# A change to a kernel

A Trainium2 kernel in raw Bass. Each change is traced through the code before it is run; then its result is given, and at the end why.

## The inputs

From the reference program:

~~~python
D_MODEL = 1024
BATCH = 1
SEQ = 256
DEPTH = 1
DEC_BATCH = 8
DEC_SEQ = 8
PAST_LEN = 2048
PAGE_SIZE = 128
N_META = 16
HEAD_DIM = 64
A_WIDTH = D_MODEL // 2
A_HEADS = A_WIDTH // HEAD_DIM
B_WIDTH = D_MODEL // 2
B_HEADS = B_WIDTH // HEAD_DIM
W_LORA = 64
A_LORA = 64
G_LORA = 128
A_PROJ = 3 * A_WIDTH + W_LORA + A_LORA + G_LORA
B_PROJ = 3 * B_WIDTH + B_HEADS
P_TOTAL = A_PROJ + B_PROJ + 2 * D_MODEL
N_GROUPS = 4
EXP_PER_GROUP = 8
N_EXPERTS = N_GROUPS * EXP_PER_GROUP
TOP_K_IN_GROUP = 2
EXPERT_FF = D_MODEL // 4
Q_BLOCK = 128
RMS_EPS = 1e-6
GN_EPS = 64e-5
NEG_INF = -1e30
kernel_name = 'rwkv7_fox_gated_hier_moe_step'
~~~

The reference program's inputs, by name, type and shape:

~~~text
x_prompt: float32 [1, 256, 1024]
x_sample: float32 [8, 8, 1024]
cache_k: float32 [1, 160, 128, 8, 64]
cache_v: float32 [1, 160, 128, 8, 64]
cache_logf: float32 [1, 160, 128, 8]
state_rwkv: float32 [1, 8, 8, 64, 64]
state_shift: float32 [1, 8, 1792]
page_table: int32 [8, 16]
meta_tokens: float32 [16, 1024]
ln1_w: float32 [1, 1024]
w_in: float32 [1, 1024, 5384]
rwkv_mu: float32 [1, 1792]
rwkv_w0: float32 [1, 512]
rwkv_w2: float32 [1, 64, 512]
rwkv_a0: float32 [1, 512]
rwkv_a2: float32 [1, 64, 512]
rwkv_g2: float32 [1, 128, 512]
rwkv_k_k: float32 [1, 512]
rwkv_k_a: float32 [1, 512]
rwkv_r_k: float32 [1, 8, 64]
rwkv_lnx_w: float32 [1, 512]
rwkv_lnx_b: float32 [1, 512]
fox_q_norm: float32 [1, 64]
fox_k_norm: float32 [1, 64]
fox_f_bias: float32 [1, 8]
proj_a: float32 [1, 512, 1024]
proj_b: float32 [1, 512, 1024]
w_out: float32 [1, 1024, 1024]
ln2_w: float32 [1, 1024]
router_grp: float32 [1, 1024, 4]
router_exp: float32 [1, 1024, 32]
exp_w1: float32 [1, 32, 1024, 256]
exp_w3: float32 [1, 32, 1024, 256]
exp_w2: float32 [1, 32, 256, 1024]
ln_f: float32 [1024]
~~~

## The kernel

This version passes the check below. Parts that the changes do not touch are left out, as marked.

~~~python
import math
import concourse.bass as bass
from concourse import mybir
from contextlib import ExitStack
DM, SEQ, NMETA, HD = 1024, 256, 16, 64
DB, DS = 8, 8
PAGE, NPAGES = 128, 16
AW = BW = DM // 2
NH = AW // HD
NPAIR = NH // 2
LORA, GL = 64, 128
AP_ = 3 * AW + 2 * LORA + GL
NG, EPG, FF = 4, 8, 256
NE = NG * EPG
LP = NMETA + SEQ
NS = DB * DS
T = LP + NS
P = 128
KT = DM // P
ROWS = [P, P, T - 2 * P]
NT = len(ROWS)
ATILES = AP_ // P
ZC = 1 + LP + DB * (1 + DS)
TW = NT * P
# ... lines 25 to 28 left out
RMS_EPS, GN_EPS, NEG = 1e-6, 64e-5, -1e30
SLOTS, SLOT = 8, 2048
CAP = 32
QE = P // CAP
NQD = NE // QE
MAXOV = 2 * (T - NMETA) // (CAP + 1)
MU, W0, A0, KK, KA, RK, LNW, LNB = (0, ATILES, ATILES + 4, ATILES + 8, ATILES + 12, ATILES + 16,
# ... lines 36 to 39 left out
        self.eng, self.sem, self.n, self.at = eng, sem, 0, 0
# ... lines 41 to 47 left out
class Space:
    def __init__(self, tensor, lo, hi):
        self.t, self.at, self.hi = tensor, lo, hi
    def __call__(self, *shape, parts=P):
        n = math.prod(shape)
        assert self.at + n <= self.hi, (self.at, n, self.hi)
        v = self.t[0:parts, self.at:self.at + n]
        self.at += n
        if len(shape) > 1:
            names = [f"d{i}" for i in range(len(shape))]
            v = v.rearrange(f"p ({' '.join(names)}) -> p {' '.join(names)}",
                            **{a: s for a, s in zip(names[1:], shape[1:])})
        return v
# ... lines 61 to 63 left out
def build(nc, A, O):
    f32, i32 = mybir.dt.float32, mybir.dt.int32
    ALU, ACT, AX = mybir.AluOpType, mybir.ActivationFunctionType, mybir.AxisListType
    add, sub, mult, vmax, vmin = ALU.add, ALU.subtract, ALU.mult, ALU.max, ALU.min
    ctx = ExitStack()
    sems = {}
    def S(name):
        if name not in sems:
            sems[name] = nc.alloc_semaphore(name=name)
        return sems[name]
# ... lines 74 to 77 left out
    with ctx:
        NF = 53000
        arena = ctx.enter_context(nc.sbuf_tensor("arena", [P, NF], f32))
        pt_row = ctx.enter_context(nc.sbuf_tensor("pt_row", [1, DB * NPAGES], i32))
        pt_col = ctx.enter_context(nc.sbuf_tensor("pt_col", [P, 1], i32))
        bank = [ctx.enter_context(nc.psum_tensor(f"bank{i}", [P, 512], f32)) for i in range(8)]
        slot = [arena[:, i * SLOT:(i + 1) * SLOT] for i in range(SLOTS)]
        full = [S(f"slot_full{i}") for i in range(SLOTS + 7)]
        keep = Space(arena, SLOTS * SLOT, NF)
        ident = keep(P)
        ones = keep(P)
        headones = keep(P)
        tri_tok = keep(P)
        n_st, n_ts, m_si = (keep(NT, CH) for _ in range(3))
# ... lines 92 to 98 stand in the diff
        obT = keep(NPAIR, T)
        q_all = keep(DB, NPAIR, 2 * DS)
        knT = keep(NPAIR, NS)
        newmask = keep(DB, NH, DS, parts=DS)
        base = keep.at
# ... lines 104 to 109 left out
        za = sp1(ATILES, ZC)
# ... lines 111 to 137 left out
        def page_numbers(sp, s, b):
            return [sp.value_load(pt_row[0:1, bass.ds(b * NPAGES + 4 * (s % 4) + n, 1)], min_val=0,
                                  max_val=A["ck"].shape[0] - 1) for n in range(4)]
        def load_pages(sp, s, pages):
            src = A["ck"] if s < 4 else A["cv"]
# ... lines 143 to 158 stand in the diff
                sp.dma_start(xt[0:NMETA, 0, :], A["meta"]).then_inc(S("x_in0"), 16)
                sp.dma_start(xt[NMETA:P, 0, :], A["xp"][0:P - NMETA, :]).then_inc(S("x_in0"), 16)
                sp.dma_start(xt[:, 1, :], A["xp"][P - NMETA:2 * P - NMETA, :]).then_inc(S("x_in1"), 16)
                sp.dma_start(xt[0:NMETA, 2, :], A["xp"][2 * P - NMETA:SEQ, :]).then_inc(S("x_in2"), 16)
                sp.dma_start(xt[NMETA:ROWS[2], 2, :], A["xs"]).then_inc(S("x_in2"), 16)
                sp.dma_start(lnb, ln_row[0, :].partition_broadcast(P)).then_inc(S("ln_in"), 16)
                for c, pair in enumerate(zslots):
                    for half, s in enumerate(pair):
                        sp.dma_start(slot[s], A["w_zb"][c, half]).then_inc(full[s], 16)
                for c, s in enumerate(aslots):
# ... lines 169 to 179 stand in the diff
                def mask(ap, pattern, op, fill, basev, cmul):
                    ch(nc.gpsimd.affine_select(out=ap, in_=ap, compare_op=op, fill=fill, base=basev,
                                               pattern=pattern, channel_multiplier=cmul))
                ch(nc.gpsimd.memset(ident, 0.0))
                mask(ident, [[-1, P]], ALU.not_equal, 1.0, 0, 1)
# ... lines 185 to 216 left out
                ch(nc.gpsimd.memset(tri_tok, 1.0))
                mask(tri_tok, [[1, P]], ALU.is_gt, 0.0, 0, -1)
# ... lines 219 to 224 stand in the diff
                pool.sem_inc(S("masks_ready"), 1)
                pool.wait_ge(S("lf_ready"), 1)
                out = S("out_done")
                for dst, dst_s, src in ((O["lf_p"], O["lf_s"], lf),):
                    nc.gpsimd.dma_start(dst[0:P, :], src[:, 0, :]).then_inc(out, 16)
                    nc.gpsimd.dma_start(dst[P:2 * P, :], src[:, 1, :]).then_inc(out, 16)
                    nc.gpsimd.dma_start(dst[2 * P:LP, :], src[0:NMETA, 2, :]).then_inc(out, 16)
                    nc.gpsimd.dma_start(dst_s, src[NMETA:ROWS[2], 2, :]).then_inc(out, 16)
                pool.wait_ge(S("cn_ready"), 1)
                nc.gpsimd.dma_start(A["cn_dram"], cn_tm[NMETA:ROWS[2], :]).then_inc(S("cn_out"), 16)
                pool.wait_ge(S("cn_out"), 16)
                nc.gpsimd.dma_start(cn8, A["cn_dram"].rearrange("(b t) h -> t b h", t=DS)).then_inc(S("cn_in"), 16)
# ... lines 237 to 386 left out
            def _(dve):
# ... lines 388 to 458 left out
                for e in range(2):
                    src = qkT[e * HD:(e + 1) * HD, 0:4, LP:T].rearrange("p g (b t) -> p b g t", b=DB)
# ... lines 461 to 481 left out
            def _(sp):
                pass
# ... lines 484 to 578 left out
        sp3 = Space(arena, base + ATILES * ZC, NF)
        low = Space(arena, base, base + ATILES * ZC)
        gate = sp3(NPAIR, T)
        bonus = sp3(NPAIR, T)
        ar = sp3(5, NPAIR, TW)
# ... lines 584 to 589 stand in the diff
        lora = sp3(2, AW)
        reset = bonus[:, 0, :]
        f4 = lambda a: a.rearrange("p g t -> p (g t)")
        dv = diff.rearrange("p j t -> p (j t)")
        tmp, pex, pin = (dv[:, i * NPAIR * T:(i + 1) * NPAIR * T].rearrange("p (g t) -> p g t", g=NPAIR)
                         for i in range(3))
        AL, BE, KA_, RH, VV = range(5)
# ... lines 597 to 696 stand in the diff
                    ch(nc.vector.scalar_tensor_tensor(out=pex[:, g, :], in0=ar[:, RH, g, 0:T],
# ... lines 698 to 715 stand in the diff
                dve.wait_ge(S("pex_ready"), 1)
                ch(nc.vector.tensor_tensor(arT(AL), kkr, pex, mult))
# ... lines 718 to 757 left out
        with nc.Block("rwkv_pairs") as block:
            @block.sync
            def _(sp):
                for g in range(NPAIR):
                    for b in range(DB):
                        sp.dma_start(stin[hs[b % 2], g, b // 2, :].rearrange("p (h k) -> p h k", h=2),
                                     A["state"][b, 2 * g:2 * g + 2].rearrange("h v k -> v h k"))\
                            .then_inc(S(f"w_state{g}"), 16)
                for g in range(NPAIR):
                    sp.wait_ge(S("w_so_sb"), g + 1)
                    for b in range(DB):
# ... lines 769 to 774 stand in the diff
                                 soutp[hs[g % 2], g // 2, :].rearrange("p (h k) -> p h k", h=2)).then_inc(S("w_out"), 16)
                sp.wait_ge(S("w_out"), 16 * (NPAIR * DB + NPAIR))
# ... lines 777 to 801 left out
            def _(pe):
# ... lines 803 to 807 left out
                def prepare(g):
# ... lines 809 to 816 left out
                    b0 = 2 + 2 * (g % 2)
# ... lines 818 to 935 left out
                for c in range(NCH):
# ... lines 937 to 946 left out
                    for src, val, first in ((ke_tm, v_tm, True), (be_tm, um, False)):
                        if not first:
                            pe.wait_ge(S("w_um"), c + 1)
                        for g in range(NPAIR):
                            for h in range(2):
                                mm = mm_(bank[0][hs[h], g * P + h * HD:g * P + h * HD + HD], src[r, g, j, hs[h]],
# ... lines 953 to 959 stand in the diff
                            for i in range(4):
# ... lines 961 to 973 left out
            def _(act):
                cp = lambda out, in_, **k: nc.scalar.activation(out, in_, ACT.Copy, **k)
# ... lines 976 to 990 left out
                for n in (2, 3, 4):
                    for g in range(NPAIR):
                        act.wait_ge(S("w_lx"), NPAIR * (n - 1) + g + 1)
                        act.wait_ge(S("w_ly"), NPAIR * (n - 1) + g + 1)
                        cp(nn[:, g].rearrange("p h j c -> p (h j c)"), bank[2 * g][:, 0:192]).then_inc(S("w_lx_sb"), 1)
                for g in range(NPAIR):
                    act.wait_ge(S("w_s0T"), g + 1)
                    cp(s0c[:, g].rearrange("p b v -> p (b v)"), bank[2 * g][:, :]).then_inc(S("w_s0_sb"), 1)
                wv = wt.rearrange("p g j (i c) -> p (g j) i c", i=4)
                act.wait_ge(S("w_wt"), 1)
                for i in (2, 3):
                    cp(wv[:, :, i, :], bank[i][:, 0:384].rearrange("p (a c) -> p a c", c=CH)).then_inc(S("w_wt_sb"), 1)
                for g in range(NPAIR):
                    act.wait_ge(S("w_x"), g + 1)
                    cp(um[:, g], b3(4 + g)).then_inc(S("w_x_sb"), 1)
                for g in range(NPAIR):
                    act.wait_ge(S("w_os"), g + 1)
# ... lines 1008 to 1013 stand in the diff
                act.wait_ge(S("w_sp_ps"), 1)
                cp(soutp.rearrange("p q t -> p (q t)"), bank[4][:, 0:2 * P]).then_inc(S("w_sp_sb"), 1)
# ... lines 1016 to 1097 left out
        oo = low(NPAIR, T)
        osq = low(NPAIR, T)
# ... lines 1100 to 1119 left out
        pTn = sp5(NH * DS, parts=DS)
        vnew = sp5(2, BW, parts=DS)
# ... lines 1122 to 1131 stand in the diff
                ch(nc.gpsimd.affine_select(out=tri_key, in_=tri_key, compare_op=ALU.is_gt, fill=0.0, base=0,
                                           pattern=[[-1, P]], channel_multiplier=1))
                ch(nc.gpsimd.affine_select(out=after, in_=tri_key, compare_op=ALU.is_ge, fill=0.0, base=NPAGES - 1,
# ... lines 1135 to 1143 left out
            @block.tensor
            def _(pe):
# ... lines 1146 to 1162 stand in the diff
                for g in range(NPAIR):
                    dve.wait_ge(S("om_ps"), g + 1)
# ... lines 1165 to 1185 stand in the diff
        cache_fills = [kneed(DB - 1, m) for m in range(4)] + [first_fill[4 + m] + 64 for m in range(4)]
        def page_load(eng, dst, src, page, sem):
# ... lines 1188 to 1193 stand in the diff
                for b in range(1, DB):
                    for m in range(4):
                        pages = [sp.value_load(pt_row[0:1, b * NPAGES + 4 * m + n:b * NPAGES + 4 * m + n + 1])
                                 for n in range(4)]
# ... lines 1198 to 1203 stand in the diff
                for n in range(4, SLOTS):
                    sp.wait_ge(S("pv_ps"), 4 * (DB - 1) + n - 3)
                    sp.dma_start(slot[n], merge_load(n)).then_inc(full[n], 16)
# ... lines 1207 to 1317 left out
            def _(act):
# ... lines 1319 to 1332 left out
                for b in range(DB):
# ... lines 1334 to 1336 left out
                    for i in range(5):
                        src, dst = ((bank[i][:, :].rearrange("p (n k) -> p n k", k=32), pp[:, :, 32 * i:32 * i + 32])
# ... lines 1339 to 1348 left out
            def _(dve):
# ... lines 1350 to 1356 left out
                def turn_bias(b):
                    src = bass.AP(rsuf.tensor, rsuf.offset + b * NPAGES * NH, [rsuf.ap[0], [NH, NPAGES], [1, 32]])
# ... lines 1359 to 1413 left out
        retire()
# ... lines 1415 to 1426 stand in the diff
                sp.dma_start(xt6[0:NMETA, 0, :], A["meta"]).then_inc(S("xr_in"), 16)
                sp.dma_start(xt6[NMETA:P, 0, :], A["xp"][0:P - NMETA, :]).then_inc(S("xr_in"), 16)
# ... lines 1429 to 1473 stand in the diff
                                                  w[:, k % 2, half * 512:(half + 1) * 512],
                                                  start=(k == 0), stop=(k == KT - 1))
                            if k == KT - 1:
# ... lines 1477 to 1490 stand in the diff
                    pool.wait_ge(S("tg_sb"), 2 * d + 2)
                    nc.gpsimd.tensor_tensor(mT[:, d, :], tga[:, d % 2, :], tgb[:, d % 2, :], add)\
                        .then_inc(S("m_ready"), 1)
# ... lines 1494 to 1506 stand in the diff
                    for half in range(2):
                        c = slice(half * 512, (half + 1) * 512)
                        dve.wait_ge(S("ho_ps"), 2 * i + half + 1)
                        nc.vector.tensor_tensor(h2[0:r, i, c], bank[2 * i + half][0:r, :], xt6[0:r, i, c], add)
# ... lines 1511 to 1536 left out
            def _(sp):
                sp.dma_start(lnb2, ln_row[1, :].partition_broadcast(P)).then_inc(S("ln2_in"), 16)
                sp.dma_start(wr, A["w_r"]).then_inc(S("wr_in"), 16)
                for part in (1, 2):
                    for j in range(QE):
                        expert_load(sp, 0, part, j)
            @block.gpsimd
            def _(pool):
                ch = Chain(pool, S("route_pool"))
                for i in range(8):
                    ch(nc.gpsimd.memset(desc[:, i:i + 1], float(EPG - i)))
                ch(nc.gpsimd.iota(iot, pattern=[[1, P]], base=0, channel_multiplier=0,
                                  allow_small_or_imprecise_dtypes=True))
                ch(nc.gpsimd.memset(one32, 1.0))
                ch(nc.gpsimd.memset(tokmask, 1.0))
                for pat, b, m in (([[P, NT]], -NMETA, 1), ([[-P, NT]], T - 1, -1)):
                    ch(nc.gpsimd.affine_select(out=tokmask, in_=tokmask, compare_op=ALU.is_ge, fill=0.0, base=b,
                                               pattern=pat, channel_multiplier=m))
                pool.sem_inc(S("rconst"), 1)
# ... lines 1556 to 1700 left out
        hT = sp9(2, P)
        yg = sp9(DM)
# ... lines 1703 to 1709 stand in the diff
        with nc.Block("moe") as block:
            @block.sync
            def _(sp):
                for q in range(1, NQD):
                    for part in range(3):
                        sp.wait_ge(S(used[part] if part < 2 else "y_ps"), q if part < 2 else 2 * q)
                        for j in range(QE):
                            expert_load(sp, q, part, j)
                    if q == OVQ - 1:
                        n_pass = sp.value_load(np_i[0:1, 0:1], min_val=1, max_val=MAXOV)
                        with sp.Fori(0, n_pass) as p:
                            e = sp.value_load(gop_i[0:1, bass.ds(p, 1)], min_val=0, max_val=NE - 1)
                            sp.wait_ge(S("o_free"), p + 1)
                            for part in range(3):
                                sp.dma_start(ow[part], A["w_exp"][bass.ds(e, 1), part]
                                             .rearrange("a p n -> (a p) n")).then_inc(ofull[part], 16)
            @block.tensor
            def _(pe):
# ... lines 1728 to 1741 left out
                def hidden(q):
# ... lines 1743 to 1745 left out
                    for k in range(KT):
                        part = k // 4
# ... lines 1748 to 1966 left out
            def _(sp):
                sp.dma_start(lnb2, ln_row[2, :].partition_broadcast(P)).then_inc(S("lnf_in"), 16)
                sp.wait_ge(S("y_ready"), 1)
                sp.dma_start(O["y_p"][0:P - NMETA, :], x2[NMETA:P, 0, :]).then_inc(S("y_out"), 16)
                sp.wait_ge(S("y_ready"), 2)
                sp.dma_start(O["y_p"][P - NMETA:2 * P - NMETA, :], x2[:, 1, :]).then_inc(S("y_out"), 16)
                sp.wait_ge(S("y_ready"), 3)
                sp.dma_start(O["y_p"][2 * P - NMETA:SEQ, :], x2[0:NMETA, 2, :]).then_inc(S("y_out"), 16)
                sp.dma_start(O["y_s"], x2[NMETA:ROWS[2], 2, :]).then_inc(S("y_out"), 16)
                sp.wait_ge(S("y_out"), 64)
            @block.scalar
            def _(act):
                for i, n in enumerate(ROWS):
                    nc.scalar.activation(jk[0:n, i, :], h2[0:n, i, :], ACT.Square,
                                         accum_out=ss[0:n, i:i + 1]).then_inc(S("ss3"), 1)
                act.wait_ge(S("ms3"), 1)
                nc.scalar.activation(rt, ms, ACT.Sqrt).then_inc(S("rt3"), 1)
            @block.vector
            def _(dve):
                ch = Chain(dve, S("final_dve"))
                dve.wait_ge(S("ss3"), 3)
                nc.vector.tensor_scalar(ms, ss, 1.0 / DM, RMS_EPS, mult, add).then_inc(S("ms3"), 1)
                dve.wait_ge(S("rt3"), 1)
                ch(nc.vector.reciprocal(rstd, rt))
                dve.wait_ge(S("lnf_in"), 16)
                for i, n in enumerate(ROWS):
                    nc.vector.scalar_tensor_tensor(out=x2[0:n, i, :], in0=h2[0:n, i, :], scalar=rstd[0:n, i:i + 1],
                                                   in1=lnb2[0:n, :], op0=mult, op1=mult).then_inc(S("y_ready"), 1)
def kernel(**inputs):
# ... lines 1996 to 2004 left out
    w_gate = w_in[:, g0:].reshape(KT, P, 2, DM // P, P).transpose(3, 1, 0, 2, 4)
    pa = x["proj_a"][0].reshape(4, P, DM // (2 * P), 2, P)
    pb = x["proj_b"][0].reshape(4, P, DM // (2 * P), 2, P)
    w_proj = _np.stack([pa, pb]).transpose(3, 2, 4, 0, 1, 5)
# ... lines 2009 to 2037 left out
    A, O, maps = {}, {}, {}
# ... lines 2039 to 2041 left out
        A[n] = nc.dram_tensor("in_" + n, a.shape, _mybir.dt.from_np(a.dtype), kind="ExternalInput").ap()
    for n, s in outs.items():
        O[n] = nc.dram_tensor("out_" + n, s, _mybir.dt.float32, kind="ExternalOutput").ap()
    A["cn_dram"] = nc.dram_tensor("cn_dram", (NS, NH), _mybir.dt.float32, kind="Internal").ap()
# ... lines 2046 to 2054 left out
~~~

## The check

Each version is built for the chip and then run in the instruction-level simulator with its race detector on. The run must end, and the outputs must be finite and agree with the reference within bounds. A version can fail by a data race, a semaphore race, a deadlock, NaN or inf, wrong values, a read of memory that it has not written, or a refusal by the build. The simulator fills memory that was never written with NaN and refuses most reads of bytes that still belong to an earlier tile. The race detector takes semaphore waits and drains, with what follows from them, as order. Queue order serves between TensorE's matmuls and transposes, except in the row-tile case below; on another engine it does not order a compute instruction's write after an earlier compute instruction's read, whatever the distance. It also counts as data races, when nothing orders them, two engines on one PSUM bank and 32-partition quadrant, reads included; two matmuls from different row tiles of one tiling mode into one bank and quadrant; and two Pool instructions in which different Q7 cores both read or both write the same 16 partitions, the cores being counted from each operand's start partition. A wait on an engine's compute instruction covers its earlier compute instructions. Most reads of SBUF or PSUM bytes last written under another tensor's name are refused, padding included.

## Change 1, to the kernel above

~~~diff
--- before.py
+++ after.py
@@ -92,7 +92,7 @@
         cm4 = keep(4)
         ident32 = keep(CH)
         prm = keep(NPRM)
-        lfb = keep(P)
+        half_bc = keep(P)
         small = keep(256)
         mark_x = keep.at
         xnT = keep(KT, T)
@@ -143,16 +143,26 @@
             for n in range(4):
                 sp.dma_start(slot[s][:, n * BW:(n + 1) * BW],
                              src[bass.ds(pages[n], 1)].rearrange("a p n -> (a p) n")).then_inc(full[s], 16)
+        gates_dram = nc.dram_tensor("gates_dram", (2 * (DM // P), P, T), f32, kind="Internal").ap()
+        NGT = 2 * (DM // P)
+        GT_PRE, GT_PAIRS = 10, 12
+        stage = [arena[:, NF - (2 - i) * T:NF - (1 - i) * T] for i in range(2)]
         def merge_load(n):
-            if n >= 12:
-                return A["w_out"][n - 12]
-            dd, part = divmod(n, 3)
-            return A["w_proj"][dd] if part == 2 else A["w_gate"][2 * dd + part]
+            return A["w_proj"][n] if n < 4 else A["w_out"][n - 4]
+        def gate_mm(pe, j, b, ks):
+            n, a = divmod(j, 2)
+            if a == 0 and ks[0] == 0:
+                pe.wait_ge(full[n], first_fill[n])
+            w = slot[n].rearrange("p (k a n) -> p k a n", k=KT, a=2)
+            for k in ks:
+                mm = nc.tensor.matmul(bank[b][:, 0:T], w[:, k, a, :], xnT[:, k, :], start=(k == 0), stop=(k == KT - 1))
+            return mm
         def expert_load(sp, q, part, j):
             s = QE * part + j
             sp.dma_start(wslot[s], A["w_exp"][QE * q + j, part]).then_inc(full[s], 16)
         zslots = [(0, 1), (2, 3), (4, 5)]
         aslots = [6, 7, 0, 1, 2, 3, 4]
+        first_fill = [16 * (2 + (s in aslots)) if s < 6 else 32 for s in range(SLOTS)]
         with nc.Block("proj") as block:
             @block.sync
             def _(sp):
@@ -169,11 +179,13 @@
                     if s < 6:
                         sp.wait_ge(S("zb_ps"), 3 * (s // 2) + 3)
                     sp.dma_start(slot[s], A["w_za"][c]).then_inc(full[s], 16)
+                for s in (5, 6, 7, 0, 1, 2, 3, 4):
+                    if s == 5:
+                        sp.wait_ge(S("zb_ps"), 9)
+                    else:
+                        sp.wait_ge(S("za_ps"), 2 * aslots.index(s) + 2)
+                    sp.dma_start(slot[s], A["w_gate"][s]).then_inc(full[s], 16)
                 sp.wait_ge(S("pt_in"), 32)
-                for s in (5, 6, 7, 0, 1, 2, 3, 4):
-                    if s != 5:
-                        sp.wait_ge(S("za_ps"), 2 * aslots.index(s) + 2)
-                    load_pages(sp, s, page_numbers(sp, s, 0))
             @block.gpsimd
             def _(pool):
                 ch = Chain(pool, S("pool_self"))
@@ -219,6 +231,9 @@
                 ch(nc.gpsimd.memset(headones, 0.0))
                 ch(nc.gpsimd.memset(headones[0:HD, 0:HD], 1.0))
                 ch(nc.gpsimd.memset(headones[HD:P, HD:P], 1.0))
+                ch(nc.gpsimd.memset(half_bc, 0.0))
+                for i in range(4):
+                    mask(half_bc.rearrange("p (e d) -> p e d", e=2), [[-16, 2], [0, HD]], ALU.not_equal, 1.0, -32 * i, 1)
                 ch(nc.gpsimd.memset(newmask, 0.0))
                 mask(newmask, [[0, DB], [0, NH], [1, DS]], ALU.is_ge, NEG, 0, -1)
                 ch(nc.gpsimd.memset(q_all, 0.0))
@@ -584,6 +599,7 @@
         pend = sp3(NPAIR, NCH + DB)
         mark3 = sp3.at
         diff = sp3(ATILES, ZC - 1)
+        DIFF = {12: 0, 13: 1, 4: 2, 5: 3, 6: 4, 7: 5, 0: 6, 1: 7, 2: 8, 3: 9, 8: 10, 9: 11, 10: 12, 11: 13}
         kraw, sg, av, cs = (sp3(NPAIR, T) for _ in range(4))
         kkr = sp3(NPAIR, T)
         z12, z13, thw, sgl = (sp3(T) for _ in range(4))
@@ -597,100 +613,171 @@
         arT = lambda i: ar[:, i, :, 0:T]
         def split(ap):
             return ap[:, 0:LP], ap[:, LP:T].rearrange("p (b t) -> p b t", b=DB)
+        strip = lambda g: slice(32 * g, 32 * g + 32)
+        head_cols = headones[:, 0:P:4]
+        kn8 = z13
         with nc.Block("rwkv_pre") as block:
             @block.sync
             def _(sp):
                 sp.dma_start(lora, A["lora"]).then_inc(S("lora_in"), 16)
+                for j in range(GT_PRE):
+                    sp.wait_ge(S("gt_sb"), j + 1)
+                    sp.dma_start(gates_dram[j], stage[j % 2]).then_inc(S(f"gt_out{j % 2}"), 16)
+                    if j % 2:
+                        s = j // 2
+                        load_pages(sp, s, page_numbers(sp, s, 0))
+                for i in range(2):
+                    sp.wait_ge(S(f"gt_out{i}"), 16 * (GT_PRE // 2))
             @block.gpsimd
             def _(pool):
                 ch = Chain(pool, S("pre_pool"))
-                nc.gpsimd.memset(ar, 0.0).then_inc(S("ar_zero"), 1)
                 ch(nc.gpsimd.memset(reset, 1.0))
                 ch(nc.gpsimd.memset(reset[:, 0:LP:CH], 0.0))
                 ch(nc.gpsimd.memset(reset[:, LP:T:DS], 0.0))
                 pool.sem_inc(S("reset_ready"), 1)
+                ch(nc.gpsimd.memset(ar.rearrange("p a g t -> p (a g) t")[:, :, T:TW], 0.0))
+                dv4 = diff[:, DIFF[8]:DIFF[8] + 4, :]
+                ch(nc.gpsimd.tensor_tensor(dv4, za[:, 8:12, 0:ZC - 1], za[:, 8:12, 1:ZC], sub))
+                for g in range(NPAIR):
+                    mu = prm[:, MU + 8 + g:MU + 9 + g]
+                    ch(nc.gpsimd.tensor_scalar(dv4[:, g, :], dv4[:, g, :], mu, None, mult))
+                    op, os_ = split(ar[:, VV, g, 0:T])
+                    ch(nc.gpsimd.tensor_tensor(op, dv4[:, g, 0:LP], za[:, 8 + g, 1:1 + LP], add))
+                    ch(nc.gpsimd.tensor_tensor(
+                        os_, dv4[:, g, LP:ZC - 1].rearrange("p (b t) -> p b t", t=DS + 1)[:, :, 1:],
+                        za[:, 8 + g, 1 + LP:ZC].rearrange("p (b t) -> p b t", t=DS + 1)[:, :, 1:], add))
+                pool.sem_inc(S("v_ready"), 1)
             @block.tensor
             def _(pe):
+                def gate_tile(j):
+                    if j >= 2:
+                        pe.wait_ge(S("gt_sb"), j - 1)
+                    gate_mm(pe, j, 6 + j % 2, range(KT)).then_inc(S("gt_ps"), 1)
+                gate_tile(0)
                 pe.wait_ge(S("lora_in"), 16)
                 pe.wait_ge(S("th_ready"), 1)
                 for g in range(NPAIR):
                     nc.tensor.matmul(bank[g][:, 0:T], lora[0:LORA, 0, g * P:(g + 1) * P], thw[0:LORA, :],
                                      start=True, stop=True).then_inc(S("w_ps"), 1)
                 for g in range(NPAIR):
-                    nc.tensor.matmul(bank[4 + g][:, 0:T], lora[LORA:P, 0, g * P:(g + 1) * P], z12[LORA:P, :],
+                    if g >= 2:
+                        pe.wait_ge(S("sg_sb"), g - 1)
+                    nc.tensor.matmul(bank[(4 + g) % 6][:, 0:T], lora[LORA:P, 0, g * P:(g + 1) * P], z12[LORA:P, :],
                                      start=True, stop=True).then_inc(S("a_ps"), 1)
+                gate_tile(1)
                 pe.wait_ge(S("sgl_ready"), 1)
-                pe.wait_ge(S("sg_sb"), 4)
-                for g in range(NPAIR):
-                    nc.tensor.matmul(bank[g][:, 0:T], lora[:, 1, g * P:(g + 1) * P], sgl,
+                for g in range(NPAIR):
+                    pe.wait_ge(S("sg_sb" if g < 2 else "a_sb"), 3 + g if g < 2 else g - 1)
+                    nc.tensor.matmul(bank[2 + g][:, 0:T], lora[:, 1, g * P:(g + 1) * P], sgl,
                                      start=True, stop=True).then_inc(S("g_ps"), 1)
+                pe.wait_ge(S("a_sb"), 3)
+                pe.wait_ge(S("kk_sq"), 1)
+                for g in range(NPAIR):
+                    mm = nc.tensor.matmul(bank[0][strip(g), 0:T], head_cols, tmp[:, g, :], start=True, stop=True)
+                mm.then_inc(S("kn_ps"), 1)
+                gate_tile(2)
+                gate_tile(3)
+                pe.wait_ge(S("kn_rc"), 1)
                 pe.wait_ge(S("a_sb"), 4)
-                pe.wait_ge(S("kk_sq"), 1)
-                for g in range(NPAIR):
-                    nc.tensor.matmul(bank[4 + g][:, 0:T], headones, tmp[:, g, :], start=True, stop=True)\
-                        .then_inc(S("kn_ps"), 1)
+                pe.wait_ge(S("gate_sb"), 3)
+                for g in range(NPAIR):
+                    nc.tensor.matmul(bank[1 + g][:, 0:T], half_bc[strip(g), :], kn8[strip(g), :], start=True, stop=True)\
+                        .then_inc(S("kb_ps"), 1)
+                gate_tile(4)
                 pe.wait_ge(S("rkk_ready"), 1)
                 pe.wait_ge(S("gate_sb"), 4)
                 for g in range(NPAIR):
-                    nc.tensor.matmul(bank[g][:, 0:T], headones, pex[:, g, :], start=True, stop=True)\
+                    if g >= 2:
+                        pe.wait_ge(S("kk_done"), g - 1)
+                    nc.tensor.matmul(bank[(5, 0, 1, 2)[g]][:, 0:T], headones, pex[:, g, :], start=True, stop=True)\
                         .then_inc(S("bon_ps"), 1)
+                for j in range(5, GT_PRE):
+                    gate_tile(j)
             @block.scalar
             def _(act):
+                def gate_out(j):
+                    act.wait_ge(S("gt_ps"), j + 1)
+                    if j >= 2:
+                        act.wait_ge(S(f"gt_out{j % 2}"), 16 * (j // 2))
+                    nc.scalar.activation(stage[j % 2], bank[6 + j % 2][:, 0:T], ACT.Copy).then_inc(S("gt_sb"), 1)
                 act.wait_ge(S("z12_ready"), 2)
                 nc.scalar.activation(thw[0:LORA, :], z12[0:LORA, :], ACT.Tanh).then_inc(S("th_ready"), 1)
                 nc.scalar.activation(sgl, z13, ACT.Sigmoid).then_inc(S("sgl_ready"), 1)
+                gate_out(0)
                 for g in range(NPAIR):
                     act.wait_ge(S("w_ps"), g + 1)
                     nc.scalar.activation(sg[:, g, :], bank[g][:, 0:T], ACT.Sigmoid, bias=prm[:, W0 + g:W0 + g + 1])\
                         .then_inc(S("sg_sb"), 1)
                 for g in range(NPAIR):
                     act.wait_ge(S("a_ps"), g + 1)
-                    nc.scalar.activation(av[:, g, :], bank[4 + g][:, 0:T], ACT.Sigmoid,
+                    nc.scalar.activation(av[:, g, :], bank[(4 + g) % 6][:, 0:T], ACT.Sigmoid,
                                          bias=prm[:, A0 + g:A0 + g + 1]).then_inc(S("a_sb"), 1)
-                act.wait_ge(S("kkr_ready"), 1)
-                nc.scalar.activation(tmp, kkr, ACT.Square).then_inc(S("kk_sq"), 1)
+                act.wait_ge(S("k_ready"), 1)
+                for g in range(NPAIR):
+                    mm = nc.scalar.activation(tmp[:, g, :], kraw[:, g, :], ACT.Square, scale=prm[:, KK + g:KK + g + 1])
+                mm.then_inc(S("kk_sq"), 1)
+                for g in range(NPAIR):
+                    mm = nc.scalar.activation(kkr[:, g, :], kraw[:, g, :], ACT.Copy, scale=prm[:, KK + g:KK + g + 1])
+                mm.then_inc(S("kkr_ready"), 1)
+                gate_out(1)
                 for g in range(NPAIR):
                     act.wait_ge(S("g_ps"), g + 1)
-                    nc.scalar.activation(gate[:, g, :], bank[g][:, 0:T], ACT.Copy).then_inc(S("gate_sb"), 1)
+                    nc.scalar.activation(gate[:, g, :], bank[2 + g][:, 0:T], ACT.Copy).then_inc(S("gate_sb"), 1)
                 act.wait_ge(S("kn_ready"), 1)
-                nc.scalar.activation(tmp, tmp, ACT.Sqrt).then_inc(S("kn_rt"), 1)
+                nc.scalar.activation(kn8, kn8, ACT.Sqrt).then_inc(S("kn_rt"), 1)
+                gate_out(2)
+                gate_out(3)
                 act.wait_ge(S("cs_ready"), 1)
-                act.wait_ge(S("bonus_ready"), 1)
+                act.wait_ge(S("rkk_ready"), 1)
                 nc.scalar.activation(pin, cs, ACT.Exp, scale=DECAY).then_inc(S("pin_ready"), 1)
+                gate_out(4)
+                act.wait_ge(S("bon_ps"), 4)
                 nc.scalar.activation(pex, sg, ACT.Exp, scale=-DECAY).then_inc(S("pex_ready"), 1)
                 nc.scalar.activation(cs, cs, ACT.Exp, scale=-DECAY).then_inc(S("p_ready"), 1)
+                for j in range(5, GT_PRE):
+                    gate_out(j)
             @block.vector
             def _(dve):
                 ch = Chain(dve, S("pre_dve"))
-                ch(nc.vector.tensor_tensor(diff, za[:, :, 0:ZC - 1], za[:, :, 1:ZC], sub))
+                def differ(j, n):
+                    ch(nc.vector.tensor_tensor(diff[:, DIFF[j]:DIFF[j] + n, :], za[:, j:j + n, 0:ZC - 1],
+                                               za[:, j:j + n, 1:ZC], sub))
                 def shifted(j, out):
                     op, os_ = split(out)
                     mu = prm[:, MU + j:MU + j + 1]
-                    nc.vector.scalar_tensor_tensor(out=op, in0=diff[:, j, 0:LP], scalar=mu, in1=za[:, j, 1:1 + LP],
+                    d = diff[:, DIFF[j], :]
+                    nc.vector.scalar_tensor_tensor(out=op, in0=d[:, 0:LP], scalar=mu, in1=za[:, j, 1:1 + LP],
                                                    op0=mult, op1=add)
                     return nc.vector.scalar_tensor_tensor(
-                        out=os_, in0=diff[:, j, LP:ZC - 1].rearrange("p (b t) -> p b t", t=DS + 1)[:, :, 1:], scalar=mu,
+                        out=os_, in0=d[:, LP:ZC - 1].rearrange("p (b t) -> p b t", t=DS + 1)[:, :, 1:], scalar=mu,
                         in1=za[:, j, 1 + LP:ZC].rearrange("p (b t) -> p b t", t=DS + 1)[:, :, 1:], op0=mult, op1=add)
+                differ(12, 2)
                 shifted(12, z12).then_inc(S("z12_ready"), 1)
                 shifted(13, z13).then_inc(S("z12_ready"), 1)
+                differ(4, 4)
                 for g in range(NPAIR):
                     ch(shifted(4 + g, kraw[:, g, :]))
-                for g in range(NPAIR):
-                    ch(nc.vector.tensor_scalar(kkr[:, g, :], kraw[:, g, :], prm[:, KK + g:KK + g + 1], None, mult))
-                dve.wait_ge(S("ar_zero"), 1)
+                dve.wait_ge(S("z12_ready"), 2)
+                dve.sem_inc(S("k_ready"), 1)
+                differ(0, 4)
                 for g in range(NPAIR):
                     ch(shifted(g, ar[:, RH, g, 0:T]))
-                    ch(shifted(8 + g, ar[:, VV, g, 0:T]))
-                dve.sem_inc(S("kkr_ready"), 1)
                 dve.wait_ge(S("reset_ready"), 1)
                 dve.wait_ge(S("sg_sb"), 4)
                 for g in range(NPAIR):
                     ch(nc.vector.tensor_tensor_scan(cs[:, g, :], reset, sg[:, g, :], 0.0, mult, add))
                 ch(nc.vector.tensor_tensor(sg, cs, sg, sub))
                 dve.sem_inc(S("cs_ready"), 1)
+                dve.wait_ge(S("kn_ps"), 1)
+                dve.wait_ge(S("sgl_ready"), 1)
+                nc.vector.tensor_scalar(kn8, bank[0][:, 0:T], 1e-24, None, vmax).then_inc(S("kn_ready"), 1)
                 dve.wait_ge(S("a_sb"), 4)
+                dve.wait_ge(S("v_ready"), 1)
                 for g in range(NPAIR):
                     ch(nc.vector.tensor_scalar(pin[:, g, :], av[:, g, :], 1.0, prm[:, KA + g:KA + g + 1], sub, mult))
+                dve.wait_ge(S("kn_rt"), 1)
+                nc.vector.reciprocal(kn8, kn8).then_inc(S("kn_rc"), 1)
+                dve.wait_ge(S("kkr_ready"), 1)
                 ch(nc.vector.scalar_tensor_tensor(out=f4(kraw), in0=f4(pin), scalar=1.0, in1=f4(kraw),
                                                   op0=add, op1=mult))
                 for g in range(NPAIR):
@@ -698,18 +785,15 @@
                                                       scalar=prm[:, RK + g:RK + g + 1], in1=kraw[:, g, :],
                                                       op0=mult, op1=mult))
                 dve.sem_inc(S("rkk_ready"), 1)
-                dve.wait_ge(S("kn_ps"), 4)
-                for g in range(NPAIR):
-                    ch(nc.vector.tensor_scalar(tmp[:, g, :], bank[4 + g][:, 0:T], 1e-24, None, vmax))
-                dve.sem_inc(S("kn_ready"), 1)
+                for g in range(NPAIR):
+                    dve.wait_ge(S("kb_ps"), g + 1)
+                    nc.vector.tensor_tensor(kkr[:, g, :], bank[1 + g][:, 0:T], kkr[:, g, :], mult)\
+                        .then_inc(S("kk_done"), 1)
+                dve.wait_ge(S("kk_done"), NPAIR)
+                ch(nc.vector.tensor_tensor(av, av, kkr, mult))
                 for g in range(NPAIR):
                     dve.wait_ge(S("bon_ps"), g + 1)
-                    ch(nc.vector.tensor_tensor(bonus[:, g, :], bank[g][:, 0:T], ar[:, VV, g, 0:T], mult))
-                dve.sem_inc(S("bonus_ready"), 1)
-                dve.wait_ge(S("kn_rt"), 1)
-                ch(nc.vector.reciprocal(f4(tmp), f4(tmp)))
-                ch(nc.vector.tensor_tensor(kkr, kkr, tmp, mult))
-                ch(nc.vector.tensor_tensor(av, av, kkr, mult))
+                    ch(nc.vector.tensor_tensor(bonus[:, g, :], bank[(5, 0, 1, 2)[g]][:, 0:T], ar[:, VV, g, 0:T], mult))
                 dve.wait_ge(S("pin_ready"), 1)
                 ch(nc.vector.tensor_tensor(arT(BE), av, pin, mult))
                 ch(nc.vector.tensor_tensor(arT(KA_), kraw, pin, mult))
@@ -769,6 +853,11 @@
                         sp.dma_start(O["rw_s"][b, 2 * g:2 * g + 2].rearrange("h v k -> v h k"),
                                      sout[hs[b % 2], g, b // 2, :].rearrange("p (h k) -> p h k", h=2))\
                             .then_inc(S("w_out"), 16)
+                for n, j in enumerate(range(GT_PRE, GT_PAIRS)):
+                    sp.wait_ge(S("w_gt_sb"), n + 1)
+                    sp.dma_start(gates_dram[j], stage[1]).then_inc(S("w_gt_out"), 16)
+                load_pages(sp, GT_PRE // 2, page_numbers(sp, GT_PRE // 2, 0))
+                sp.wait_ge(S("w_gt_out"), 16 * (GT_PAIRS - GT_PRE))
                 sp.wait_ge(S("w_sp_sb"), 1)
                 for g in range(NPAIR):
                     sp.dma_start(O["rw_p"][2 * g:2 * g + 2].rearrange("h v k -> v h k"),
@@ -953,7 +1042,13 @@
                                          val[r, g, j, hs[h]], start=first and g == 0,
                                          stop=not first and g == NPAIR - 1)
                     mm.then_inc(S("w_sp"), 1)
+                    if c < 8:
+                        n, q = divmod(c, 4)
+                        mm = gate_mm(pe, GT_PRE + n, 2 + n, range(2 * q, 2 * q + 2))
+                        if q == 3:
+                            mm.then_inc(S("w_gt"), 1)
                 pe.wait_ge(S("w_s"), NCH)
+                pe.wait_ge(S("w_gt_sb"), GT_PAIRS - GT_PRE)
                 for g in range(NPAIR):
                     for j in range(NT):
                         for h in range(2):
@@ -1008,6 +1103,11 @@
                     cp(ar[:, AL, g, LP:T], bank[5][:, 0:NS]).then_inc(S("w_os_sb"), 1)
                     act.wait_ge(S("w_so"), g + 1)
                     cp(sout[:, g].rearrange("p q t -> p (q t)"), bank[6][:, :]).then_inc(S("w_so_sb"), 1)
+                for n in range(GT_PAIRS - GT_PRE):
+                    act.wait_ge(S("w_gt"), n + 1)
+                    if n:
+                        act.wait_ge(S("w_gt_out"), 16 * n)
+                    cp(stage[1], bank[2 + n][:, 0:T]).then_inc(S("w_gt_sb"), 1)
                 act.wait_ge(S("w_or"), NCH)
                 for g in range(NPAIR):
                     cp(ar[:, AL, g, 0:LP], bank[4 + g][:, P:P + LP]).then_inc(S("w_o1_sb"), 1)
@@ -1122,10 +1222,25 @@
         mx, nm, sums, rs = (sp5(n) for n in (5, 1, 5, 2))
         after = sp5(P)
         assert mark3 <= mark_const
+        ovs = Space(arena, mark3, NF)(T)
+        NPOST = NGT - GT_PAIRS
         with nc.Block("rwkv_post") as block:
+            @block.sync
+            def _(sp):
+                for n in range(NPOST):
+                    j = GT_PAIRS + n
+                    sp.wait_ge(S("p_gt_sb"), n + 1)
+                    sp.dma_start(gates_dram[j], stage[j % 2]).then_inc(S(f"p_gt_out{j % 2}"), 16)
+                    if j % 2:
+                        load_pages(sp, j // 2, page_numbers(sp, j // 2, 0))
+                for i in range(2):
+                    sp.wait_ge(S(f"p_gt_out{i}"), 16 * (NPOST // 2))
             @block.gpsimd
             def _(pool):
                 ch = Chain(pool, S("post_pool"))
+                for g in range(NPAIR):
+                    ch(nc.gpsimd.tensor_scalar(bonus[:, g, :], bonus[:, g, :], prm[:, LNB + g:LNB + g + 1], None, add))
+                pool.sem_inc(S("bonus_b"), 1)
                 nc.gpsimd.indirect_dma_start(lfg, None, A["clf"], bass.IndirectOffsetOnAxis(ap=pt_col[:, 0:1], axis=0))\
                     .then_inc(S("lfg_in"), 16)
                 ch(nc.gpsimd.memset(tri_key, 1.0))
@@ -1146,17 +1261,39 @@
                 for g in range(NPAIR):
                     nc.tensor.matmul(bank[g][:, 0:T], headones, oT(g), start=True, stop=True)\
                         .then_inc(S("om_ps"), 1)
+                def gate_tile(j):
+                    n = j - GT_PAIRS
+                    if n >= 2:
+                        pe.wait_ge(S("p_gt_sb"), n - 1)
+                    gate_mm(pe, j, 6 + j % 2, range(KT)).then_inc(S("p_gt"), 1)
+                gate_tile(GT_PAIRS)
                 for g in range(NPAIR):
                     pe.wait_ge(S("osq_ready"), g + 1)
-                    nc.tensor.matmul(bank[4 + g][:, 0:T], headones, osq[:, g, :], start=True, stop=True)\
-                        .then_inc(S("ov_ps"), 1)
+                    mm = nc.tensor.matmul(bank[4][strip(g), 0:T], head_cols, osq[:, g, :], start=True, stop=True)
+                mm.then_inc(S("ov_ps"), 1)
+                gate_tile(GT_PAIRS + 1)
+                pe.wait_ge(S("ov_rc"), 1)
+                for g in range(NPAIR):
+                    nc.tensor.matmul(bank[g][:, 0:T], half_bc[strip(g), :], ovs[strip(g), :], start=True, stop=True)\
+                        .then_inc(S("ob_ps"), 1)
+                for j in range(GT_PAIRS + 2, NGT):
+                    gate_tile(j)
             @block.scalar
             def _(act):
+                def gate_out(j):
+                    n = j - GT_PAIRS
+                    act.wait_ge(S("p_gt"), n + 1)
+                    if n >= 2:
+                        act.wait_ge(S(f"p_gt_out{j % 2}"), 16 * (n // 2))
+                    nc.scalar.activation(stage[j % 2], bank[6 + j % 2][:, 0:T], ACT.Copy).then_inc(S("p_gt_sb"), 1)
                 for g in range(NPAIR):
                     act.wait_ge(S("oc_ready"), g + 1)
                     nc.scalar.activation(osq[:, g, :], oo[:, g, :], ACT.Square).then_inc(S("osq_ready"), 1)
+                gate_out(GT_PAIRS)
                 act.wait_ge(S("ov_ready"), 1)
-                nc.scalar.activation(osq, osq, ACT.Sqrt).then_inc(S("ort_ready"), 1)
+                nc.scalar.activation(ovs, ovs, ACT.Sqrt).then_inc(S("ort_ready"), 1)
+                for j in range(GT_PAIRS + 1, NGT):
+                    gate_out(j)
             @block.vector
             def _(dve):
                 ch = Chain(dve, S("post_dve"))
@@ -1165,21 +1302,20 @@
                     nc.vector.scalar_tensor_tensor(out=oo[:, g, :], in0=bank[g][:, 0:T], scalar=-1.0 / HD, in1=oT(g),
                                                    op0=mult, op1=add).then_inc(S("oc_ready"), 1)
                 dve.wait_ge(S("oc_ready"), 4)
-                for g in range(NPAIR):
-                    dve.wait_ge(S("ov_ps"), g + 1)
-                    ch(nc.vector.tensor_scalar(osq[:, g, :], bank[4 + g][:, 0:T], 1.0 / HD, GN_EPS, mult, add))
-                dve.sem_inc(S("ov_ready"), 1)
+                dve.wait_ge(S("ov_ps"), 1)
+                nc.vector.tensor_scalar(ovs, bank[4][:, 0:T], 1.0 / HD, GN_EPS, mult, add).then_inc(S("ov_ready"), 1)
                 dve.wait_ge(S("ort_ready"), 1)
-                ch(nc.vector.reciprocal(f4(osq), f4(osq)))
-                ch(nc.vector.tensor_tensor(oo, oo, osq, mult))
-                for g in range(NPAIR):
-                    ch(nc.vector.tensor_scalar(oo[:, g, :], oo[:, g, :], prm[:, LNW + g:LNW + g + 1],
-                                               prm[:, LNB + g:LNB + g + 1], mult, add))
+                nc.vector.reciprocal(ovs, ovs).then_inc(S("ov_rc"), 1)
+                for g in range(NPAIR):
+                    dve.wait_ge(S("ob_ps"), g + 1)
+                    ch(nc.vector.scalar_tensor_tensor(out=oo[:, g, :], in0=oo[:, g, :],
+                                                      scalar=prm[:, LNW + g:LNW + g + 1], in1=bank[g][:, 0:T],
+                                                      op0=mult, op1=mult))
+                dve.wait_ge(S("bonus_b"), 1)
                 ch(nc.vector.tensor_tensor(oo, oo, bonus, add))
                 ch(nc.vector.tensor_tensor(gate, gate, oo, mult))
         retire()
         valid = ident.rearrange("p (g c) -> p g c", g=NPAIR)[:, :, 0:2 * DS]
-        first_fill = [16 * (1 + (s in aslots)) if s < 6 else 16 for s in range(SLOTS)]
         vpool = [S(f"v_full{m}") for m in range(4)]
         kneed = lambda b, m: first_fill[m] + 64 * (b + 1)
         vneed = lambda b, m: (vpool[m], 64 * b) if b else (full[4 + m], first_fill[4 + m] + 64)
@@ -1188,6 +1324,8 @@
             eng.dma_start(dst, src[bass.ds(page, 1)].rearrange("a p n -> (a p) n")).then_inc(sem, 16)
         def page_part(s, n):
             return s[:, n * BW:(n + 1) * BW]
+        gsb = Space(arena, base + ATILES * ZC + NPAIR * T, NF)(NGT, T)
+        gates_in = nc.alloc_semaphore(name="gates_in")
         with nc.Block("cache") as block:
             @block.sync
             def _(sp):
@@ -1198,6 +1336,8 @@
                         sp.wait_ge(S("kT_done"), 4 * (b - 1) + m + 1)
                         for n in range(4):
                             page_load(sp, page_part(slot[m], n), A["ck"], pages[n], full[m])
+                sp.wait_ge(S("sco_ps"), DB - 1)
+                sp.dma_start(gsb, gates_dram.rearrange("j p t -> p j t")).then_inc(gates_in, 16)
                 for n in range(4):
                     sp.wait_ge(S("kT_done"), 4 * (DB - 1) + n + 1)
                     sp.dma_start(slot[n], merge_load(n)).then_inc(full[n], 16)
@@ -1415,12 +1555,12 @@
         sp6 = Space(arena, base + ATILES * ZC + NPAIR * T, NF)
         h2 = sp6(NT, DM)
         mark6 = sp6.at
+        sp6.at += NGT * T - NT * DM
         mT = sp6(KT, T)
         xt6 = sp6(NT, DM)
-        sga, sgb, tga, tgb = (sp6(2, T) for _ in range(4))
-        mfills = cache_fills
+        tga, tgb = (sp6(2, T) for _ in range(2))
+        mfills = [f + 16 for f in cache_fills]
         ND = DM // P
-        WO = 12
         with nc.Block("merge") as block:
             @block.sync
             def _(sp):
@@ -1429,45 +1569,32 @@
                 sp.dma_start(xt6[:, 1, :], A["xp"][P - NMETA:2 * P - NMETA, :]).then_inc(S("xr_in"), 16)
                 sp.dma_start(xt6[0:NMETA, 2, :], A["xp"][2 * P - NMETA:SEQ, :]).then_inc(S("xr_in"), 16)
                 sp.dma_start(xt6[NMETA:ROWS[2], 2, :], A["xs"]).then_inc(S("xr_in"), 16)
-                for n in range(SLOTS, WO + 4):
-                    dd, part = divmod(n - SLOTS, 3)
-                    sp.wait_ge(S("mg_ps"), 8 * dd + (2, 6, 8)[part])
-                    sp.dma_start(slot[n % SLOTS], merge_load(n)).then_inc(full[n % SLOTS], 16)
                 for j in range(QE):
-                    dd, part = divmod(SLOTS + j, 3)
-                    sp.wait_ge(S("mg_ps"), 8 * dd + (2, 6, 8)[part])
+                    sp.wait_ge(S("mg_ps"), 4 * j + 4)
                     expert_load(sp, 0, 0, j)
             @block.tensor
             def _(pe):
-                def have(n):
-                    pe.wait_ge(full[n % SLOTS], mfills[n % SLOTS] + 16 * (n // SLOTS + 1))
                 for d in range(ND):
-                    b0 = 4 * (d % 2)
-                    n = 3 * (d // 2) + d % 2
-                    have(n)
-                    if d >= 2:
-                        pe.wait_ge(S("sgm_sb"), 2 * (d - 2) + 2)
-                        pe.wait_ge(S("tg_sb"), 2 * (d - 2) + 2)
-                    w = slot[n % SLOTS].rearrange("p (k a n) -> p k a n", k=KT, a=2)
-                    for a in range(2):
-                        for k in range(KT):
-                            mm = nc.tensor.matmul(bank[b0 + a][:, 0:T], w[:, k, a, :], xnT[:, k, :],
-                                                  start=(k == 0), stop=(k == KT - 1))
-                        mm.then_inc(S("mg_ps"), 1)
-                    n = 3 * (d // 2) + 2
-                    have(n)
-                    w = slot[n % SLOTS].rearrange("p (d a k n) -> p d a k n", d=2, a=2, k=4)
+                    b0 = 2 * (d % 4)
+                    n = d // 2
+                    if d % 2 == 0:
+                        pe.wait_ge(full[n], mfills[n])
+                    if d >= 4:
+                        pe.wait_ge(S("tg_sb"), 2 * (d - 4) + 2)
+                    w = slot[n].rearrange("p (d a k n) -> p d a k n", d=2, a=2, k=4)
                     for a, src in enumerate((gate, obT)):
                         for k in range(4):
-                            mm = nc.tensor.matmul(bank[b0 + 2 + a][:, 0:T], w[:, d % 2, a, k, :], src[:, k, :],
+                            mm = nc.tensor.matmul(bank[b0 + a][:, 0:T], w[:, d % 2, a, k, :], src[:, k, :],
                                                   start=(k == 0), stop=(k == 3))
                         mm.then_inc(S("mg_ps"), 1)
-                pe.wait_ge(S("m_ready"), ND)
+                pe.wait_ge(S("m_ready"), ND - 1)
                 for k in range(KT):
-                    n = WO + k // 2
+                    n = 4 + k // 2
                     if k % 2 == 0:
-                        have(n)
-                    w = slot[n % SLOTS].rearrange("p (k n) -> p k n", k=2)
+                        pe.wait_ge(full[n], mfills[n])
+                    if k == KT - 1:
+                        pe.wait_ge(S("m_ready"), ND)
+                    w = slot[n].rearrange("p (k n) -> p k n", k=2)
                     for i, r in enumerate(ROWS):
                         for half in range(2):
                             mm = nc.tensor.matmul(bank[2 * i + half][0:r, :], mT[:, k, i * P:i * P + r],
@@ -1477,14 +1604,10 @@
                                 mm.then_inc(S("ho_ps"), 1)
             @block.scalar
             def _(act):
+                act.wait_ge(gates_in, 16)
                 for d in range(ND):
-                    b0 = 4 * (d % 2)
-                    if d >= 2:
-                        act.wait_ge(S("tg_sb"), 2 * (d - 2) + 2)
-                    for a, sgx in enumerate((sga, sgb)):
-                        act.wait_ge(S("mg_ps"), 4 * d + a + 1)
-                        nc.scalar.activation(sgx[:, d % 2, :], bank[b0 + a][:, 0:T], ACT.Sigmoid)\
-                            .then_inc(S("sgm_sb"), 1)
+                    nc.scalar.activation(gsb[:, 2 * d:2 * d + 2, :], gsb[:, 2 * d:2 * d + 2, :], ACT.Sigmoid)\
+                        .then_inc(S("sgm_sb"), 1)
             @block.gpsimd
             def _(pool):
                 for d in range(ND):
@@ -1494,13 +1617,13 @@
             @block.vector
             def _(dve):
                 for d in range(ND):
-                    b0 = 4 * (d % 2)
+                    b0 = 2 * (d % 4)
                     if d >= 2:
                         dve.wait_ge(S("m_ready"), d - 1)
-                    for a, (sgx, tgx) in enumerate(((sga, tga), (sgb, tgb))):
-                        dve.wait_ge(S("sgm_sb"), 2 * d + a + 1)
-                        dve.wait_ge(S("mg_ps"), 4 * d + 2 + a + 1)
-                        nc.vector.tensor_tensor(tgx[:, d % 2, :], bank[b0 + 2 + a][:, 0:T], sgx[:, d % 2, :], mult)\
+                    dve.wait_ge(S("sgm_sb"), d + 1)
+                    for a, tgx in enumerate((tga, tgb)):
+                        dve.wait_ge(S("mg_ps"), 2 * d + a + 1)
+                        nc.vector.tensor_tensor(tgx[:, d % 2, :], bank[b0 + a][:, 0:T], gsb[:, 2 * d + a, :], mult)\
                             .then_inc(S("tg_sb"), 1)
                 dve.wait_ge(S("xr_in"), 80)
                 for i, r in enumerate(ROWS):
@@ -1703,7 +1826,7 @@
         osel, oselw = (sp9(NT, P) for _ in range(2))
         ofull = full[12:15]
         ow = wslot[12:15]
-        efills = [mfills[s] + 32 if s < SLOTS else 0 for s in range(3 * QE)]
+        efills = [mfills[s] if s < SLOTS else 0 for s in range(3 * QE)]
         OVQ = 3
         used = ("w13a_used", "w13b_used")
         ybank = (0, 1, 2, 3, 6, 7)
~~~

### Trace

1. Hunks, in order.
 - `lfb` becomes `half_bc`, the same `keep(P)`.
 - `gates_dram`, `stage`, `merge_load`, `gate_mm` and `first_fill` are defined. Proj now loads `w_gate` into the slots in place of pages.
 - Pool builds `half_bc`.
 - Pre: `DIFF` reorders `diff`. V goes to Pool. Norms go to 32-row strips in bank 0. Gate tiles 0..9 use banks 6/7.
 - Pairs: tiles 10 and 11 use banks 2/3 and `stage[1]`.
 - Post: tiles 12..15, variance in strips, and `ovs`.
 - Cache: DMA into `gsb`.
 - Merge: sigmoids on `gsb`, banks `2*(d%4)`, new fill counts; `efills` drops its +32.

2. Fill counts. Slots 0..4 get z, a and gate loads, which is 48. Slot 5 gets z and gate, 32; slots 6 and 7 get a and gate, 32. The expression `16 * (2 + (s in aslots)) if s < 6 else 32` gives 48, 32 and 32. Pages add 64, so `kneed` and `vneed` stay consistent. `mfills` adds one load of 16. `efills` formerly counted two merge loads and now counts one, inside `mfills`. The counts agree.

3. Could a gate load overwrite a slot still in use? Slot 5 waits `zb_ps` 9 and the others wait `za_ps` for their own index. Page loads in pre follow `gt_sb` of the odd tile; ACT's copy follows `gt_ps`, so PE has finished both tiles of that slot. PE's wait on `full[n]` also precedes the next increment. Closed. `pt_in` is still waited on in proj, before any `value_load`.

4. `half_bc`: the condition is `p - 32*i - 16*e != 0`, so ones land at row 32i for columns 0..63 and at row 32i+16 for columns 64..127. `headones[:, 0:P:4]` has 32 columns, the first 16 from head 0. Strip g therefore holds head 0 in rows 0..15 and head 1 in rows 16..31. Broadcasting from rows 0 and 16 is right.

5. Does `diff` aliasing hurt? A row is 344 elements and T is 336. `tmp` is 0..1344 (rows 0..3: channels 12, 13, 4, 5), `pex` 1344..2688, `pin` 2688..4032. ACT writes `tmp` after `k_ready`, which follows the reads of those channels and `z12_ready` 2. DVE's `differ(0, 4)` writes 2064..3440, clear of `tmp`. Pool's rows 10..13 begin at 3440 and overlap `pin`; `dve.wait_ge(S("v_ready"), 1)` precedes the first `pin` write. No conflict.

6. Bank reuse in pre.
 - The `a` tiles use 4, 5, 0, 1, with `sg_sb` 1 and 2 freeing banks 0 and 1. This also orders row tile 64 after row tile 0.
 - The `g` tiles use 2..5, waiting `sg_sb` 3, 4 then `a_sb` 1, 2.
 - The kn strips in bank 0 wait `a_sb` 3. They are four column tiles in separate quadrants; the Trainium skill's PSUM page says a start clears only the quadrants written, so the strips do not clear each other.
 - kb uses banks 1..4, one row tile per bank, after `a_sb` 4 and `gate_sb` 3.
 - bon uses 5, 0, 1, 2: `gate_sb` 4, `kn_rc` and `kk_done` 1, 2 free them.
 Every reuse has its wait.

7. Deadlock in pre? PE runs gate 2 and 3 before `kn_rc`. ACT does Sqrt after `kn_ready`, then `gate_out(2)` and `(3)`, whose matmuls wait on `gt_sb` 1 and 2 and, for tile 2, on `full[1]`, whose gate load is issued in proj. DVE's `rkk_ready` needs `kn_rt` and `kkr_ready`, both earlier on ACT. `gate_out(4)` follows kb, which needs `kn_rc`. `bon_ps` 4 needs `kk_done`. No cycle appears. Stage reuse: tile j waits `gt_out{j%2}` 16*(j//2), which is 16 for j=2 and 64 for j=9; one DMA per semaphore is in flight.

8. `kn8 = z13`: DVE overwrites it after `sgl_ready`, ACT's only read of `z13`. `kkr` and `kraw`: ACT's reads end at `kkr_ready`, before DVE rewrites `kraw`. ACT's `pin` write follows `rkk_ready`, and its `pex` write follows `bon_ps` 4. `ar` loses the full memset, yet all five 0:T planes are still written and T:TW is zeroed. V is read for bonus after `v_ready`.

9. Space in pre: assuming CH = 32 and NCH = 9, base is 22958, za ends at 27788, `ar` at 38156, `mark3` is 38224, `diff` ends at 43040, the four arrays at 48416, `kkr` at 49760, z tiles at 51104, `lora` at 52128. Stage begins at 52328, 800 bytes later. It fits.

10. Pairs: tiles 10 and 11 take two k steps per chunk over c = 0..7, and start and stop fall at k 0 and 7. ACT's second copy waits `w_gt_out` 16, and SP issues that after its state stores. `bank[6][:, :]` is read by ACT for `w_so` before the `w_or` columns of banks 4..7; PE raises `w_gt` in the chunk loop, ahead of its wait on `w_gt_sb`, so ACT is not held by the later PE wait as far as the printed lines show. Whether banks 2/3 and `stage[1]` are otherwise idle lies in omitted lines.

11. Post: bank 4 holds the variance strips, and banks 0..3 are reused after `ov_rc`, which follows `oc_ready` 4. PE issues tile 13 before waiting `ov_rc`; ACT copies it after Sqrt; no cycle. `p_gt_out` reaches 32 per parity. LNB is added into `bonus` by Pool, and `bonus_b` guards the DVE read. The arithmetic is equivalent. `ovs` spans 38224..38560, but the assert states only `mark3 <= mark_const`; the placement of `tri_key` is omitted.

12. Cache: `gsb` spans 29132..34508 and is written after `sco_ps` 7. That fits a first buffer last used by batch 6, but the buffer lines are omitted. `gates_in` is allocated outside `S`. All stores to `gates_dram` were waited on by SP in their own blocks.

13. Merge: tile 2d+a matches `gsb[:, 2 * d + a]`. Bank reuse for d>=4 waits `tg_sb` of d-4. The output matmuls use banks 0..5 after `m_ready` 7, which covers d=4..6; k=7 waits 8. `h2` overlaps `gsb`, but `ho_ps` follows `m_ready` 8, thus all gate reads. Expert loads wait `mg_ps` 4j+4, when both d of slot j are done.

14. Operand legality: `strip(3)` starts at partition 96, as a K=32 row tile and as an output. The Trainium skill's TensorE page allows tile starts 0/32/64/96. Whether the builder wants an explicit tile position there, where these calls use plain `nc.tensor.matmul`, is not shown. DVE reads one PSUM operand per instruction, and Pool touches none.

15. Weighing: no printed line yields a fault. The riskiest new access is the reuse of bank 0 and banks 1..4 by strip matmuls, closed by `a_sb`, `gate_sb` and `kn_rc`. Residual risk lies in hidden space (`stage[1]`, `ovs`, `gsb`) and the partition-96 operands. The forecast is a pass.

Verdict before the run: it passes the check (chance of passing: 68 in 100).

### Result

The version passed the check. It also gave the right result on a Trainium2 chip.

## Why change 1 passed

A near version deadlocked:

~~~text
DeadlockException: Deadlock detected!
simulate(): machine quiescent with 50 timeline(s) still parked — deadlock:
  core 0 I-10494: parked on SemWait { wait: SyncWait { sync_type: semaphore, id: 116, ant_name: Some("w13b_used"), wait_mode: sem_ge_imm, wait_value: Some(1), wait_reg: None }, receive_overhead_ns: 8 }
  core 0 I-10697: parked on SemWait { wait: SyncWait { sync_type: semaphore, id: 145, ant_name: Some("sig_ready"), wait_mode: sem_ge_imm, wait_value: Some(1), wait_reg: None }, receive_overhead_ns: 7 }
[cut]
~~~

From that version to this one:

~~~diff
--- before.py
+++ after.py
@@ -1827,5 +1827,5 @@
         ofull = full[12:15]
         ow = wslot[12:15]
-        efills = [mfills[s] + 32 if s < SLOTS else 0 for s in range(3 * QE)]
+        efills = [mfills[s] if s < SLOTS else 0 for s in range(3 * QE)]
         OVQ = 3
         used = ("w13a_used", "w13b_used")
~~~

The fill counts could most easily have broken. Slot semaphores are never reset, so every wait carries the sum of earlier loads. `merge_load` now fills each slot once: slots 0 to 3 with `w_proj`, 4 to 7 with `w_out`. `mfills = [f + 16 for f in cache_fills]` counts that load, and `mfills[s] if s < SLOTS else 0` adds nothing before the experts.

The near version kept `+ 32`, right when `mfills` was `cache_fills` and two merge loads per slot followed. Against the new `mfills` the base is 32 too high, two loads that nobody issues. After `expert_load` for `q` 0, the semaphore stands 16 above `mfills[s]`. SP loads `q` 1 only after `sp.wait_ge(S(used[part] if part < 2 else "y_ps"), ...)`. The message shows a wait for `w13b_used` to reach 1: that use never comes. Likely TensorE waits on a fill count built from `efills`, but that wait is in left-out lines, as is `sig_ready`. The cut message names neither that wait nor why `w13a_used` is not the one listed. The rule, a wait must not ask for more than the increments actually issued, comes from the code; the message shows only the deadlock, and the one differing line ties it to the count.

The trace in hindsight. The forecast was right. Step 2 decided it: it recounted first fills (48, 32, 32), the 64 of pages, and the single merge load now inside `mfills`. Step 9's space sum recounts, with `CH` 32 borne out by `bank[2 * g][:, 0:192]`; it uses the partly hidden `NPRM`. Step 15 named strip matmuls as the riskiest access; the near version points to step 2's counts. Steps 10, 11 and 12 rested on left-out lines for banks 2 and 3, `stage[1]`, `ovs` and `gsb`; step 14 left partition 96 operands open. The pass, and the right result on the chip, settle those doubts for this version.

To carry over. When a change alters how many loads fill a buffer whose semaphore is never reset, recount every later wait derived from that count, including bases in subsequent blocks such as `efills`.
